# A change to a kernel

A Trainium2 kernel in Tile. Each change is traced through the code before it is run; then its result is given, and at the end why.

## The inputs

From the reference program:

~~~python
D_MODEL = 1024
BATCH = 1
SEQ = 2048
DEPTH = 1
HEAD_DIM = 64
GLA_WIDTH = 3 * D_MODEL // 8
HGRN_WIDTH = 3 * D_MODEL // 8
MLSTM_WIDTH = D_MODEL - GLA_WIDTH - HGRN_WIDTH
GLA_HEADS = GLA_WIDTH // HEAD_DIM
GLA_DK = HEAD_DIM // 2
GLA_GATE_RANK = 16
GLA_GATE_TAU = 16.0
HGRN_HEADS = HGRN_WIDTH // HEAD_DIM
HGRN_DK = HEAD_DIM
MLSTM_HEADS = MLSTM_WIDTH // HEAD_DIM
MLSTM_CONV = 4
D_FF = 4 * D_MODEL
CHUNK = 64
EPS = 1e-6
IN_SPLITS = (GLA_HEADS * GLA_DK, GLA_HEADS * GLA_DK, GLA_WIDTH, GLA_GATE_RANK, GLA_WIDTH,
             HGRN_HEADS * HGRN_DK, HGRN_HEADS * HGRN_DK, HGRN_WIDTH, HGRN_WIDTH,
             2 * MLSTM_WIDTH, MLSTM_WIDTH, MLSTM_HEADS, MLSTM_HEADS, MLSTM_WIDTH)
D_IN = sum(IN_SPLITS)
IN_OFFSETS = tuple(int(o) for o in np.cumsum(IN_SPLITS)[:-1])
kernel_name = 'hybrid_gla_hgrn2_mlstm_adaln_trunk'
_first_inputs = setup_inputs
_narrow_inputs = setup_inputs
~~~

The reference program's inputs, by name, type and shape:

~~~text
x: float32 [1, 2048, 1024]
c: float32 [1, 1024]
w_ada: float32 [1, 1024, 6144]
b_ada: float32 [1, 6144]
norm_mix: float32 [1, 1024]
norm_mlp: float32 [1, 1024]
w_in: float32 [1, 1024, 3736]
gla_w_gate: float32 [1, 16, 192]
gla_b_gate: float32 [1, 192]
gla_norm: float32 [1, 64]
hgrn_lb_logits: float32 [1, 384]
hgrn_norm: float32 [1, 64]
mlstm_conv: float32 [1, 4, 512]
mlstm_gate_b: float32 [1, 8]
mlstm_norm: float32 [1, 256]
w_out: float32 [1, 1024, 1024]
w_ff1: float32 [1, 1024, 4096]
w_ff2: float32 [1, 4096, 1024]
final_norm: float32 [1024]
~~~

## The kernel

This version passes the check below. Parts that the changes do not touch are left out, as marked.

~~~python
import numpy as np
from contextlib import ExitStack
import concourse.bass as bass
from concourse import mybir
F32 = mybir.dt.float32
F32R = mybir.dt.float32r
AF = mybir.ActivationFunctionType
ALU = mybir.AluOpType
AX = mybir.AxisListType
PSUM = bass.MemoryType.PSUM
DRAM = bass.MemoryType.DRAM
P = 128
S = 2048
D = 1024
KT = D // P
TQ = 512
NQ = S // TQ
EPS = 1e-6
NEG = -1e30
GW, HW_, MW = 384, 384, 256
OFF = {}
_o = 0
for _n, _w in (("gq", 192), ("gk", 192), ("gv", 384), ("glow", 16), ("gout", 384),
               ("hq", 384), ("hf", 384), ("hi", 384), ("hout", 384),
               ("mqk", 512), ("mv", 256), ("mi", 4), ("mf", 4), ("mout", 256)):
    OFF[_n] = (_o, _w)
    _o += _w
D_IN = _o
GROUPS = [("f", (("hf", 0, 384),)),
          ("q", (("glow", 0, 16), ("mi", 0, 4), ("mf", 0, 4), ("hq", 0, 384))),
          ("conv", (("mqk", 0, 512),)),
          ("hout", (("hout", 0, 384),)),
          ("gout", (("gout", 0, 384),)),
          ("m", (("mout", 0, 256), ("mv", 0, 256))),
          ("gqk", (("gq", 0, 192), ("gk", 0, 192))),
          ("hi", (("hi", 0, 384),)),
          ("gv", (("gv", 0, 384),))]
GN = [sum(e - b for _, b, e in g) for _, g in GROUPS]
class _K:
    pass
def _chain(gens):
    for g in gens:
        yield from g
def _layout(inp):
    f = lambda n: np.asarray(inp[n])
    a = {}
    x = f("x")[0]
    xt = x.T
    a["xq"] = xt.reshape(KT, P, NQ, TQ).transpose(2, 0, 1, 3)
    a["wada"] = f("w_ada")[0].reshape(KT, P, 6, 4, 256).transpose(2, 3, 1, 0, 4)
    w_in = f("w_in")[0]
    for g, (_, names) in enumerate(GROUPS):
        cols = np.concatenate([w_in[:, OFF[n][0] + b:OFF[n][0] + e] for n, b, e in names], axis=1)
        a[f"wg{g}"] = cols.reshape(KT, P, GN[g]).transpose(1, 0, 2)
    a["wo"] = f("w_out")[0].reshape(KT, P, KT, P).transpose(2, 1, 0, 3)
    a["w1"] = f("w_ff1")[0].reshape(KT, P, 32, P).transpose(2, 1, 0, 3)
    a["w2"] = f("w_ff2")[0].reshape(8, 4, P, 4, 2, P).transpose(0, 3, 2, 4, 1, 5)
    col = lambda v: np.asarray(v).reshape(-1, P).T
    gains = np.concatenate([np.tile(f("gla_norm")[0], 6), np.tile(f("hgrn_norm")[0], 6),
                            f("mlstm_norm")[0]])
    conv = f("mlstm_conv")[0].reshape(4, 4, P).transpose(2, 1, 0).reshape(P, 16)
    a["pc"] = np.concatenate([col(f("c")[0]), col(f("b_ada")[0]), col(f("norm_mix")[0]),
                              col(f("norm_mlp")[0]), col(f("final_norm")), col(gains), conv], axis=1)
    a["lbr"] = f("hgrn_lb_logits")
    a["gateb"] = f("mlstm_gate_b")[0].reshape(2, 4).T
    a["wgate"] = np.concatenate([f("gla_w_gate")[0], f("gla_b_gate")], axis=0)
    a = {k: np.ascontiguousarray(v) for k, v in a.items()}
    j = np.arange(P)
    cst = np.zeros((P, 652), np.float32)
    cst[:, 0:128] = np.eye(P)
    cst[:, 128:256] = 1.0
    cst[:, 256:264] = (j[:, None] // 16 == np.arange(8)[None, :])
    cst[:, 264:392] = np.where(j[:, None] <= j[None, :], 0.0, NEG)
    for pr in range(2):
        cst[:, 392 + pr * 128:520 + pr * 128] = (j[:, None] % 32 == 2 * pr + j[None, :] // 64)
    cst[:, 648:652] = (j[:, None] // 32 == np.arange(4)[None, :])
    a["cst"] = cst
    return a
PC_C, PC_B, PC_NM, PC_NF, PC_FN, PC_G, PC_CV = 0, 8, 56, 64, 72, 80, 88
def trunk(ctx, tc, I, out, stage=9):
    nc = tc.nc
    V, A, G, T = nc.vector, nc.scalar, nc.gpsimd, nc.tensor
    dma = nc.sync.dma_start
    dma_m = G.dma_start
    dma_s = G.dma_start
    pool = lambda name, bufs=1, **k: ctx.enter_context(tc.tile_pool(name=name, bufs=bufs, **k))
    cp = pool("cp")
    dp = pool("dp", space=DRAM)
    psd = pool("psd", 4, space=PSUM)
    psm = pool("psm", 4, space=PSUM)
    mpx, ipx = ExitStack(), ExitStack()
    mpool = lambda name, bufs: mpx.enter_context(tc.tile_pool(name=name, bufs=bufs, side="right"))
    m1 = mpool("m1", 1)
    wp = pool("wp")
    ipool = ipx.enter_context(tc.tile_pool(name="ip", bufs=1))
    cst = cp.tile([P, 652], F32, name="cst")
    dma(out=cst, in_=I["cst"])
    ident = cst[:, 0:128]
    ones = cst[:, 128:256]
    bmask = cst[:, 256:264]
    cmask = cst[:, 264:392]
    pc = cp.tile([P, 104], F32, name="pc")
    dma(out=pc, in_=I["pc"])
    gateb = cp.tile([4, 2], F32, name="gateb")
    dma(out=gateb, in_=I["gateb"])
    wgate = cp.tile([17, 192], F32, name="wgate")
    dma(out=wgate, in_=I["wgate"])
    mod = cp.tile([P, 48], F32, name="mod")
    A1 = cp.tile([P, 16], F32, name="A1")
    cond = cp.tile([P, 8], F32, name="cond")
    epsb = cp.tile([P, 1], F32, name="epsb")
    V.memset(epsb, EPS)
    R = _K()
    R.zq = [dp.tile([TQ, 3, 576], F32, name=f"zq{q}") for q in range(NQ)]
    R.zv = [dp.tile([TQ, 1024], F32, name=f"zv{q}") for q in range(NQ)]
    R.zg = [dp.tile([TQ, 1024], F32, name=f"zg{q}") for q in range(NQ)]
    R.zm = [dp.tile([4, P, TQ], F32, name=f"zm{q}") for q in range(NQ)]
    gm = [cp.tile([P, 2, 128], F32, name=f"gm{i}") for i in range(NQ)]
    for t_ in gm:
        V.memset(t_, 0.0)
    def ahead():
        return tc.high_priority(offset=AHEAD)
    def mm(ps, l, r, start, stop):
        T.matmul(out=ps, lhsT=l, rhs=r, start=start, stop=stop)
    def ln_exp(after):
        with tc.issue_after(after.ins):
            p_ = A.preload_act_table_set("natural_log_exp_and_others")
        return tc.issue_after(p_.ins)
    def split(hi, lo, src):
        A.copy(out=hi, in_=src)
        V.tensor_tensor(out=lo, in0=src, in1=hi.bitcast(F32), op=ALU.subtract)
    def weights(src, n):
        with ahead():
            raw = wp.tile([P, 1024], F32, tag="raw", name="raw", bufs=2)
            r = raw[:, 0:n]
            dma(out=r, in_=src)
            wt = wp.tile([P, 2, 1024], F32R, tag="wt", name="wt", bufs=3)
            split(wt[:, 0, 0:n], wt[:, 1, 0:n], r)
        return wt[:, :, 0:n]
    def ring():
        return wp.tile([P, 2, TQ], F32R, tag="ht", name="ht", bufs=10)
    def m5(shape=(P, TQ)):
        return wp.tile(list(shape), F32, tag="m5", name="m5", bufs=4)
    def stat(tag, bufs):
        return wp.tile([P, TQ], F32, tag=tag, name=tag, bufs=bufs)
    def modulate(hi, lo, src, rs, a_, b_):
        V.scalar_tensor_tensor(out=src, in0=src, scalar=a_, in1=rs, op0=ALU.mult, op1=ALU.mult)
        A.activation(out=hi, in_=src, func=AF.Identity, bias=b_)
        V.scalar_tensor_tensor(out=lo, in0=src, scalar=b_, in1=hi.bitcast(F32), op0=ALU.add, op1=ALU.subtract)
    def sq_acc(sm, src, first):
        if first:
            return A.activation(out=sm, in_=src, func=AF.Square)
        sq = m5()
        last = A.activation(out=sq, in_=src, func=AF.Square)
        V.scalar_tensor_tensor(out=sm, in0=sm, scalar=EPS / 7 * KT, in1=sq, op0=ALU.add, op1=ALU.add)
        return last
    def newton(x, y, t, scale):
        V.tensor_scalar(out=x, in0=x, scalar1=scale, scalar2=EPS, op0=ALU.mult, op1=ALU.add)
        V.tensor_tensor(out=t, in0=y, in1=y, op=ALU.mult)
        V.scalar_tensor_tensor(out=t, in0=t, scalar=-0.5, in1=x, op0=ALU.mult, op1=ALU.mult)
        V.scalar_tensor_tensor(out=y, in0=t, scalar=1.5, in1=y, op0=ALU.add, op1=ALU.mult)
    def rstd(dst, sm, last):
        ps = psd.tile([P, 512], F32, tag="psd", name="ps_ms")
        mm(ps, ones, sm, True, True)
        with ln_exp(last):
            A.activation(out=dst, in_=ps, func=AF.Ln, scale=1.0 / D)
            A.activation(out=dst, in_=dst, func=AF.Exp, scale=-0.5)
        V.tensor_tensor(out=sm, in0=dst, in1=dst, op=ALU.mult)
        V.scalar_tensor_tensor(out=sm, in0=ps, scalar=-0.5 / D, in1=sm, op0=ALU.mult, op1=ALU.mult)
        V.scalar_tensor_tensor(out=dst, in0=sm, scalar=1.5, in1=dst, op0=ALU.add, op1=ALU.mult)
    ada_tags = ["blk", "zt"]
    def ada(m, c, on_pe=False):
        ws = []
        for k in range(0, KT, 2):
            ada_tags.append(ada_tags.pop(0))
            t = m1.tile([P, 2, 256], F32, tag=ada_tags[-1], name="ada_w", bufs=3 if ada_tags[-1] in ("blk", "zt") else 1)
            dma(out=t, in_=I["wada"][m, c, :, k:k + 2, :])
            ws.append(t)
        w = lambda k: ws[k // 2][:, k % 2, :]
        psc = psm.tile([P, 512], F32, tag="psm", name="ps_ada")
        if on_pe:
            for j in range(2):
                for k in range(KT):
                    mm(psc[:, j:j + 1], w(k)[:, 128 * j:128 * j + 128], cond[:, k:k + 1], k == 0, k == KT - 1)
        else:
            acc = m1.tile([P, 256], F32, tag="prod", name="ada_acc")
            V.tensor_scalar(out=acc, in0=w(0), scalar1=cond[:, 0:1], scalar2=None, op0=ALU.mult)
            for k in range(1, KT):
                V.scalar_tensor_tensor(out=acc, in0=w(k), scalar=cond[:, k:k + 1], in1=acc,
                                       op0=ALU.mult, op1=ALU.add)
            yield
            for j in range(2):
                mm(psc[:, j:j + 1], acc[:, 128 * j:128 * j + 128], ones[:, 0:1], True, True)
        o = 8 * m + 2 * c
        V.tensor_tensor(out=mod[:, o:o + 2], in0=psc[:, 0:2], in1=pc[:, PC_B + o:PC_B + o + 2], op=ALU.add)
        if m in (1, 4):
            oa, on = (0, PC_NM) if m == 1 else (8, PC_NF)
            V.scalar_tensor_tensor(out=A1[:, oa + 2 * c:oa + 2 * c + 2], in0=mod[:, o:o + 2], scalar=1.0,
                                   in1=pc[:, on + 2 * c:on + 2 * c + 2], op0=ALU.add, op1=ALU.mult)
        yield
    A.activation(out=cond, in_=pc[:, PC_C:PC_C + 8], func=AF.Sigmoid)
    V.tensor_tensor(out=cond, in0=cond, in1=pc[:, PC_C:PC_C + 8], op=ALU.mult)
    R.sd = [dp.tile([TQ, 576], F32, name=f"sd{q}") for q in range(NQ)]
    R.al = [dp.tile([4, 4, 128], F32, name=f"al{q}") for q in range(NQ)]
    R.zx = [dp.tile([P, KT, TQ], F32, name=f"zx{q}") for q in range(NQ)]
    SH = m1.tile([P, 3, 128], F32, name="SH")
    SG3 = m1.tile([P, 256], F32, name="SG3")
    SG4 = m1.tile([P, 128], F32, name="SG4")
    SC = m1.tile([P, 2, 130], F32, name="SC")
    zero = m1.tile([P, 384], F32R, name="zero")
    vaug = m1.tile([P, 4, 65], F32, name="vaug")
    mcar = m1.tile([4, 1], F32, name="mcar")
    Sd = m1.tile([P, 784], F32, name="Sd")
    for t_ in (SH, SG3, SG4, SC, mcar, Sd):
        G.memset(t_, 0.0)
    G.memset(vaug, 1.0)
    A.activation(out=zero, in_=cst[:, 0:384], func=AF.Copy, scale=0.0)
    def block_pass(q, s):
        c0 = (lambda g: 96 * g + 48 * s) if s < 2 else (lambda g: 384 + 48 * g)
        t = []
        for i in range(3):
            t.append(m1.tile([P, 16, 48], F32, tag="blk", name="blk", bufs=3))
            for g in range(4):
                src = R.zq[q][:, i, c0(g):c0(g) + 48].rearrange("(b t) c -> b t c", t=16)
                dma_m(out=t[i][32 * g:32 * g + 32], in_=src)
        prod = m1.tile([P, 16, 48], F32, tag="prod", name="prod")
        sdt = Sd
        s49 = sdt.rearrange("p (j x) -> p j x", x=49)
        yield
        for d in range(16):
            n = 16 - d
            if d:
                V.tensor_tensor(out=t[1][:, 0:n, :], in0=t[1][:, 0:n, :], in1=t[2][:, d:16, :], op=ALU.mult)
            V.tensor_tensor(out=prod[:, 0:n, :], in0=t[1][:, 0:n, :], in1=t[0][:, d:16, :], op=ALU.mult)
            V.tensor_reduce(out=s49[:, 0:n, d:d + 33:16],
                            in_=prod[:, 0:n, :].rearrange("p j (u c) -> p j u c", c=16),
                            op=ALU.add, axis=AX.X)
            yield 0.15 * n + 0.2
        s48 = sdt[:, 0:768].rearrange("p (j x) -> p j x", x=48)
        for g in range(4):
            o = (6 * g + 3 * s) * 16 if s < 2 else 384 + 48 * g
            dma_m(out=R.sd[q][:, o:o + 48].rearrange("(b j) x -> b j x", j=16), in_=s48[32 * g:32 * g + 32])
        yield
    def gates(q):
        g = gm[q]
        li, y = g[:, 0, :], g[:, 1, :]
        w = lambda n, c=128: m1.tile([P, c], F32, tag="g_" + n, name="g_" + n)
        al, mt, b, be, lf, sm = w("al"), w("mt", 129), w("b"), w("be"), w("lf"), w("sm", 6)
        last = A.activation(out=al, in_=y, func=AF.Abs)
        V.tensor_scalar(out=lf, in0=y, scalar1=0.0, scalar2=None, op0=ALU.min)
# ... lines 251 to 253 left out
        V.tensor_tensor(out=lf, in0=lf, in1=al, op=ALU.subtract)
        V.tensor_tensor_scan(out=b, data0=ones, data1=lf, initial=0.0, op0=ALU.mult, op1=ALU.add)
        V.memset(mt, 0.0)
        for n in range(4):
            r = slice(32 * n, 32 * n + 4)
            V.tensor_copy(out=mt[r, 0:1], in_=mcar if n == 0 else mt[32 * n - 32:32 * n - 28, 128:129])
            V.tensor_tensor_scan(out=mt[r, 1:129], data0=lf[r, :], data1=li[r, :], initial=mt[r, 0:1],
                                 op0=ALU.add, op1=ALU.max)
        V.tensor_copy(out=mcar, in_=mt[96:100, 128:129])
        yield
        V.tensor_tensor(out=al, in0=b, in1=mt[:, 1:129], op=ALU.subtract)
        V.tensor_tensor(out=be, in0=li, in1=b, op=ALU.subtract)
        for n in range(4):
            dma_m(out=R.al[q][n], in_=al[32 * n:32 * n + 4, :])
        ps = psm.tile([P, 512], F32, tag="psm", name="ps_g")
        tr = lambda i, t: T.transpose(out=ps[:, 128 * i:128 * i + 128], in_=t, identity=ident)
        tr(0, be)
        V.tensor_tensor(out=sm[:, 0:1], in0=b[:, 127:128], in1=mt[:, 128:129], op=ALU.subtract)
        V.tensor_tensor(out=sm[:, 1:2], in0=sm[:, 0:1], in1=mt[:, 0:1], op=ALU.add)
        with ln_exp(last):
            A.activation(out=al, in_=al, func=AF.Exp, bias=mt[:, 0:1])
# ... lines 275 to 277 left out
        V.tensor_scalar(out=lf, in0=lf, scalar1=0.125, scalar2=None, op0=ALU.mult)
        V.tensor_scalar(out=sm[:, 2:6], in0=cst[:, 648:652], scalar1=sm[:, 1:2], scalar2=None, op0=ALU.mult)
# ... lines 280 to 282 left out
        gT = m1.tile([P, 4, 4, 4], F32, tag="gT", name="gT", bufs=2)
        V.tensor_copy(out=gT, in_=ps.rearrange("p (i n x) -> p i n x", i=4, n=4)[:, :, :, 0:4])
        ps = psm.tile([P, 512], F32, tag="psm", name="ps_sc")
        for pr in range(2):
            mm(ps[:, 4 * pr:4 * pr + 4], cst[:, 392 + 128 * pr:520 + 128 * pr], sm[:, 2:6], True, True)
        sc = m1.tile([P, 2, 4], F32, tag="sc", name="sc", bufs=2)
        V.tensor_copy(out=sc, in_=ps[:, 0:8].rearrange("p (a c) -> p a c", a=2))
        R.gT, R.sc = gT, sc
        yield
    rows = lambda n: slice(128 * n, 128 * n + 128)
    def load_zt(q, n, L):
        L.zt = []
        for i in range(3):
            t = m1.tile([P, 576], F32, tag="zt", name="zt", bufs=3)
            dma_m(out=t, in_=R.zq[q][rows(n), i])
            L.zt.append(t)
    def load_v(q, n, L):
        L.v = m1.tile([P, 1024], F32, tag="v", name="v")
        dma_m(out=L.v, in_=R.zv[q][rows(n)])
    def load_qk(q, n, L):
        L.qk = m1.tile([P, 4, 128], F32, tag="mqk", name="mqk_t")
        dma_m(out=L.qk, in_=R.zm[q].rearrange("c p t -> p c t")[:, :, rows(n)])
    def load_al(q, n, L):
        L.al = m1.tile([P, 4, 128], F32, tag="alb", name="alb")
        dma_m(out=L.al, in_=R.al[q][n][None].to_broadcast([P, 4, 128]))
    def load_sd(q, n, L):
        L.sd = m1.tile([P, 576], F32, tag="sdt", name="sdt")
        dma_m(out=L.sd, in_=R.sd[q][rows(n)])
    def load_g(q, n, L):
        L.g = m1.tile([P, 1024], F32, tag="gate", name="gate")
        dma_m(out=L.g, in_=R.zg[q][rows(n)])
    def chunk(q, n, L, N):
        nxt = (lambda f: f(q, n + 1, N)) if N else (lambda f: None)
        pt = lambda nm: psm.tile([P, 512], F32, tag="psm", name=nm)
        X = m1.tile([P, 15, 128], F32, tag="X", name="X")
        cs = (0, 128, 256, 384, 448)
        for b4 in range(4):
            ps = pt("ps_t")
            ns = min(4, 15 - 4 * b4)
            for j in range(ns):
                i, ct = divmod(4 * b4 + j, 5)
                T.transpose(out=ps[:, 128 * j:128 * j + 128], in_=L.zt[i][:, cs[ct]:cs[ct] + 128], identity=ident)
            A.copy(out=X[:, 4 * b4:4 * b4 + ns, :], in_=ps[:, 0:128 * ns].rearrange("p (a c) -> p a c", c=128))
            yield
        Q, K, F = X[:, 0:5, :], X[:, 5:10, :], X[:, 10:15, :]
        Tt = m1.tile([P, 640], F32, tag="Tt", name="Tt")
        bl = lambda t, L_: t.rearrange("p a (n h l) -> p (a n) h l", h=2, l=L_)
        V.tensor_tensor(out=Q, in0=Q, in1=F, op=ALU.mult)
        Tl = F.rearrange("p a t -> p (a t)")
# ... lines 332 to 348 left out
        Q128 = m1.tile([P, 5, 128], F32, tag="Q128", name="Q128")
        K128 = m1.tile([P, 5, 128], F32, tag="K128", name="K128")
        t16 = Tl.rearrange("p (n h) -> p n h", h=2)
        Qv, Kv, Q32v = bl(Q, 16), bl(K, 16), bl(Q32, 16)
        K16 = m1.tile([P, 20, 16], F32, tag="K16", name="K16")
        K64 = m1.tile([P, 5, 64], F32, tag="K64", name="K64")
        Q64 = m1.tile([P, 5, 64], F32, tag="Q64", name="Q64")
        A.copy(out=K16, in_=Kv[:, :, 0, :])
        A.copy(out=Q32v[:, :, 0, :], in_=Qv[:, :, 0, :])
        V.tensor_tensor(out=Q32v[:, :, 1, :], in0=Qv[:, :, 1, :],
                        in1=t16[:, :, 0:1].to_broadcast([P, 20, 16]), op=ALU.mult)
        V.tensor_tensor(out=Kv[:, :, 0, :], in0=Kv[:, :, 0, :],
                        in1=t16[:, :, 1:2].to_broadcast([P, 20, 16]), op=ALU.mult)
        T32 = Tt[:, off:off + 20].rearrange("p (a c) -> p a c", c=4)
        V.tensor_tensor(out=Tt[:, off:off + 20], in0=t16[:, :, 0], in1=t16[:, :, 1], op=ALU.mult)
# ... lines 364 to 367 left out
        V.tensor_tensor(out=Tt[:, off:off + 10], in0=t32[:, :, 0], in1=t32[:, :, 1], op=ALU.mult)
        V.tensor_tensor(out=T128, in0=T64[:, :, 0], in1=T64[:, :, 1], op=ALU.mult)
        yield
        sc_ = lambda o, i, t, w: V.tensor_tensor(out=o, in0=i, in1=t.to_broadcast([P, 5, w]), op=ALU.mult)
        sc_(K64[:, :, 0:32], K[:, :, 0:32], T32[:, :, 1:2], 32)
        sc_(Q64[:, :, 32:64], Q32[:, :, 96:128], T32[:, :, 2:3], 32)
# ... lines 374 to 385 left out
        for o in range(2):
            r = slice(64 * o, 64 * o + 64)
            for i in range(2):
                mm(pqk[o][:, 128 * i:128 * i + 128], L.qk[r, 2 + i, :], L.qk[r, i, :], True, True)
        pe = L.al
        for h in range(4):
            V.scalar_tensor_tensor(out=pe[:, h, :], in0=L.al[:, h, :], scalar=gT[0][:, h:h + 1], in1=cmask,
                                   op0=ALU.add, op1=ALU.min)
        with ln_exp(last):
            A.activation(out=pe, in_=pe, func=AF.Exp)
# ... lines 396 to 402 left out
        kw = m1.tile([P, 4, 64], F32, tag="sq", name="kw")
        V.tensor_tensor(out=kw, in0=psk[:, 0:256].rearrange("p (h c) -> p h c", c=64),
                        in1=gT[3][:, :, None].to_broadcast([P, 4, 64]), op=ALU.mult)
        yield
        dsum = m1.tile([P, 12, 16], F32, tag="dsum", name="dsum")
        V.tensor_reduce(out=dsum[:, 0:6, :], in_=L.sd[:, 0:384].rearrange("p (h e t) -> p h t e", e=4, t=16),
                        op=ALU.add, axis=AX.X)
        sg = L.sd[:, 384:576].rearrange("p (h e t) -> p h e t", e=2, t=16)
        V.tensor_tensor(out=dsum[:, 6:12, :], in0=sg[:, :, 0, :], in1=sg[:, :, 1, :], op=ALU.add)
        td = m1.tile([P, 12, 8, 16], F32, tag="tm", name="td")
        for b_ in range(8):
# ... lines 414 to 416 left out
        for pr in range(2):
            mm(psi[:, 130 * pr:130 * pr + 130], L.qk[:, pr, :], SC[:, pr, :], True, True)
        hi_ = m1.tile([P, 4, 65], F32, tag="hi_", name="hi_")
        V.tensor_tensor(out=hi_, in0=psi[:, 0:260].rearrange("p (h c) -> p h c", c=65),
                        in1=gT[1][:, :, None].to_broadcast([P, 4, 65]), op=ALU.mult)
        psv = pt("ps_mv")
        for h in range(4):
            mm(psv[:, 65 * h:65 * h + 65], pe[:, h, :], vaug[:, h, :], True, True)
        V.tensor_tensor(out=hi_, in0=hi_, in1=psv[:, 0:260].rearrange("p (h c) -> p h c", c=65), op=ALU.add)
        psu = pt("ps_mu")
        for pr in range(2):
            mm(psu[:, 130 * pr:130 * pr + 130], kw[:, 2 * pr:2 * pr + 2, :].rearrange("p h c -> p (h c)"),
               vaug[:, 2 * pr:2 * pr + 2, :].rearrange("p h c -> p (h c)"), True, True)
        for h in range(4):
            pr, r, c = h // 2, slice(64 * (h % 2), 64 * (h % 2) + 64), 65 * (h % 2)
            V.scalar_tensor_tensor(out=SC[r, pr, c:c + 65], in0=SC[r, pr, c:c + 65],
                                   scalar=sc[r, pr, n:n + 1], in1=psu[r, 130 * pr + c:130 * pr + c + 65],
                                   op0=ALU.mult, op1=ALU.add)
        yield
        nxt(load_qk)
        nxt(load_al)
        st = m1.tile([P, 56], F32, tag="st40", name="st40")
        den, mu, ss, rs = st[:, 0:4], st[:, 4:8], st[:, 8:24], st[:, 24:40]
        V.scalar_tensor_tensor(out=den, in0=hi_[:, :, 64], scalar=-1.0, in1=hi_[:, :, 64],
                               op0=ALU.mult, op1=ALU.max)
        V.tensor_tensor(out=den, in0=den, in1=gT[2], op=ALU.max)
        V.reciprocal(out=den, in_=den)
        h_ = hi_[:, :, 0:64]
        V.tensor_tensor(out=h_, in0=h_, in1=den[:, :, None].to_broadcast([P, 4, 64]), op=ALU.mult)
        V.tensor_reduce(out=mu, in_=h_, op=ALU.add, axis=AX.X)
        V.tensor_scalar(out=mu, in0=mu, scalar1=1.0 / 64, scalar2=None, op0=ALU.mult)
        V.tensor_tensor(out=h_, in0=h_, in1=mu[:, :, None].to_broadcast([P, 4, 64]), op=ALU.subtract)
        sq = m1.tile([P, 6, 64], F32, tag="sq", name="sq")
        A.activation(out=sq[:, 0:4, :], in_=h_, func=AF.Square)
        V.tensor_reduce(out=ss[:, 12:16], in_=sq[:, 0:4, :], op=ALU.add, axis=AX.X)
        yield
        heads = [(h // 2, 64 * (h % 2), 64) for h in range(6)] + \
                [(3, 32 * h, 32) for h in range(4)] + [(4, 64 + 32 * h, 32) for h in range(2)]
        at_of = {}
        for hs in ((0, 2, 4), (1, 3, 5), (6,), (7,), (8, 10), (9, 11)):
# ... lines 457 to 459 left out
            r = slice(r0, r0 + kk)
            mm(ps[:, 0:128 * nh], zero[r, 0:128], zero[r, 0:128 * nh], True, False)
            for j, hd in enumerate(hs):
                ct = heads[hd][0]
                o = 128 * j
                mm(ps[0:64, o + 64:o + 128], K64[r, ct, :], Q64[r, ct, :], False, False)
                for a in (0, 64):
                    mm(ps[a:a + 32, o + a + 32:o + a + 64], K[r, ct, a:a + 32], Q32[r, ct, a + 32:a + 64],
                       False, False)
                for b_ in range(4):
                    a = 32 * b_
                    mm(ps[a:a + 16, o + a + 16:o + a + 32], K16[r, 4 * ct + b_],
                       Q[r, ct, a + 16:a + 32], False, j == nh - 1)
            at = td[:, hs[0]:hs[-1] + 1:2].rearrange("p a b c -> p a (b c)")
            V.tensor_tensor(out=at, in0=ps[:, 0:128 * nh].rearrange("p (a c) -> p a c", a=nh), in1=at, op=ALU.add)
            for hd in hs:
                at_of[hd] = td[:, hd].rearrange("p b c -> p (b c)")
            yield
        ps1, ps2 = pt("ps_k1"), pt("ps_k2")
        ku = m1.tile([P, 640], F32, tag="ku", name="ku")
        for ct in range(5):
            T.transpose(out=(ps1[:, 128 * ct:128 * ct + 128] if ct < 4 else ps2[:, 0:128]), in_=K128[:, ct, :],
                        identity=ident)
        A.copy(out=ku[:, 0:512], in_=ps1)
# ... lines 484 to 486 left out
        for pr in range(3):
            mm(poh[:, 128 * pr:128 * pr + 128], Q128[:, pr, :], SH[:, pr, :], True, False)
            for h in (2 * pr, 2 * pr + 1):
                mm(poh[:, 64 * h:64 * h + 64], at_of[h], L.v[:, 384 + 64 * h:448 + 64 * h], False, h == 2 * pr + 1)
        psu = pt("ps_uh")
        for pr in range(3):
            mm(psu[:, 128 * pr:128 * pr + 128], ku[:, 128 * pr:128 * pr + 128],
               L.v[:, 384 + 128 * pr:512 + 128 * pr], True, True)
        for h in range(6):
            pr, r, c = h // 2, slice(64 * (h % 2), 64 * (h % 2) + 64), 64 * (h % 2)
            V.scalar_tensor_tensor(out=SH[r, pr, c:c + 64], in0=SH[r, pr, c:c + 64], scalar=T128[r, pr:pr + 1],
                                   in1=psu[r, 128 * pr + c:128 * pr + c + 64], op0=ALU.mult, op1=ALU.add)
        sq = m1.tile([P, 6, 64], F32, tag="sq", name="sq")
        A.activation(out=sq, in_=poh[:, 0:384].rearrange("p (h c) -> p h c", c=64), func=AF.Square)
        V.tensor_reduce(out=ss[:, 6:12], in_=sq, op=ALU.add, axis=AX.X)
# ... lines 502 to 520 left out
        sq = m1.tile([P, 6, 64], F32, tag="sq", name="sq")
        last = A.activation(out=sq, in_=pog[:, 0:384].rearrange("p (h c) -> p h c", c=64), func=AF.Square)
        V.tensor_reduce(out=ss[:, 0:6], in_=sq, op=ALU.add, axis=AX.X)
# ... lines 524 to 530 left out
    def chunk_out(q, n, L):
        pt = lambda nm: psm.tile([P, 512], F32, tag="psm", name=nm)
        poh, pog, h_, rs = L.parts
        hv = lambda t, o, k: t[:, o:o + 64 * k].rearrange("p (h c) -> p h c", c=64)
        mx = m1.tile([P, 1024], F32, tag="tm", name="mx")
# ... lines 536 to 541 left out
        V.tensor_tensor(out=hv(mx, 768, 4), in0=h_, in1=rs[:, 12:16, None].to_broadcast([P, 4, 64]), op=ALU.mult)
        V.tensor_tensor(out=mx, in0=mx, in1=L.g, op=ALU.mult)
# ... lines 544 to 557 left out
    def both(a, b):
        its = [a, b]
        while its:
            for g in list(its):
                try:
                    yield next(g)
                except StopIteration:
                    its.remove(g)
    def mix(q):
        Ls = [_K() for _ in range(4)]
        for f in (load_zt, load_qk, load_v):
            f(q, 0, Ls[0])
        yield from gates(q)
        load_al(q, 0, Ls[0])
        load_sd(q, 0, Ls[0])
        tail = iter(())
        for n in range(4):
            yield from both(chunk(q, n, Ls[n], Ls[n + 1] if n < 3 else None), tail)
            tail = chunk_out(q, n, Ls[n])
        yield from tail
    PASSES = ((0, 0), (0, 1), (1, 0))
    hist = cp.tile([P, 4, 3], F32, name="hist")
    V.memset(hist, 0.0)
    lb = ipool.tile([P, 2, 384], F32, name="lb")
    glT = ipool.tile([17, TQ], F32, name="glT")
    V.memset(glT, 1.0)
    def lower_bound():
        lbw = m1.tile([P, 384], F32, tag="prod", name="lbw")
        dma(out=lbw, in_=I["lbr"].to_broadcast([P, 384]))
        V.tensor_tensor(out=lbw, in0=lbw, in1=lbw, op=ALU.subtract)
        A.activation(out=lbw, in_=lbw, func=AF.Exp)
        V.reciprocal(out=lb[:, 1, :], in_=lbw)
        V.tensor_tensor(out=lbw, in0=lbw, in1=lb[:, 1, :], op=ALU.mult)
        V.tensor_tensor(out=lb[:, 0, :], in0=lbw, in1=lbw, op=ALU.subtract)
        V.tensor_scalar(out=lb[:, 1, :], in0=lb[:, 0, :], scalar1=-1.0, scalar2=1.0, op0=ALU.mult, op1=ALU.add)
    def load_x(q, k):
        xk = m5()
        dma(out=xk, in_=I["xq"][q, k])
        return xk
    def h_stats(xs):
        sm = stat("sm", 2)
        for k in range(KT):
            last = sq_acc(sm, xs(k), k == 0)
        rs = stat("rs", 1)
        rstd(rs, sm, last)
        return rs
    def h_k(k, xk, rs):
        ht = ring()
        modulate(ht[:, 0], ht[:, 1], xk, rs, A1[:, k:k + 1], mod[:, k:k + 1])
        return ht
    def inproj(q, hts, nxt):
        zq, zv, zg = R.zq[q], R.zv[q], R.zg[q]
        st_ = lambda n, tag="st", bufs=3: ipool.tile([P, n], F32, tag=tag, name=tag, bufs=bufs)
        def silu(out, src):
            A.activation(out=out, in_=src, func=AF.Sigmoid)
            V.tensor_tensor(out=out, in0=src, in1=out, op=ALU.mult)
        def conv(ct, src):
# ... lines 615 to 618 left out
            y = st_(512)
            cw = lambda t: pc[:, PC_CV + 4 * ct + t:PC_CV + 4 * ct + t + 1]
            A.activation(out=y, in_=raw[:, 0:512], func=AF.Copy, scale=cw(0))
            for t in range(1, 4):
                V.scalar_tensor_tensor(out=y, in0=raw[:, t:t + 512], scalar=cw(t), in1=y,
                                       op0=ALU.mult, op1=ALU.add)
            A.activation(out=raw[:, 0:512], in_=y, func=AF.Sigmoid)
            V.tensor_tensor(out=y, in0=y, in1=raw[:, 0:512], op=ALU.mult)
            dma_s(out=R.zm[q][ct], in_=y)
        def evac(kind, ti, ps, n):
# ... lines 629 to 632 left out
            if kind == "f":
# ... lines 634 to 636 left out
                V.tensor_tensor(out=s_, in0=s_, in1=lb[:, 1, :], op=ALU.mult)
                V.tensor_tensor(out=s_, in0=s_, in1=lb[:, 0, :], op=ALU.add)
                V.tensor_tensor(out=k_, in0=k_, in1=lb[:, 1, :], op=ALU.mult)
                dma_s(out=zq[r, 2, 0:384], in_=s_)
                dma_s(out=zq[r, 1, 0:384], in_=k_)
            elif kind == "q":
                silu(s_[:, 0:384], ps[:, 24:408])
                V.tensor_copy(out=s_[:, 384:408], in_=ps[:, 0:24])
                gate_in(q, ti, s_[:, 384:408])
                dma_s(out=zq[r, 0, 0:384], in_=s_[:, 0:384])
            elif kind == "gqk":
                A.activation(out=s_[:, 0:192], in_=ps[:, 0:192], func=AF.Copy, scale=float(32 ** -0.5))
                A.copy(out=s_[:, 192:384], in_=ps[:, 192:384])
                dma_s(out=zq[r, 0:2, 384:576], in_=s_.rearrange("p (a c) -> p a c", a=2))
            elif kind == "m":
                A.activation(out=s_[:, 0:256], in_=ps[:, 0:256], func=AF.Sigmoid)
                A.copy(out=s_[:, 256:512], in_=ps[:, 256:512])
                dma_s(out=zg[r, 768:1024], in_=s_[:, 0:256])
                dma_s(out=zv[r, 768:1024], in_=s_[:, 256:512])
            elif kind in ("hi", "gv"):
                A.copy(out=s_, in_=ps[:, 0:n])
                o = 384 if kind == "hi" else 0
                dma_s(out=zv[r, o:o + n], in_=s_)
            else:
                if kind == "hout":
                    A.activation(out=s_, in_=ps[:, 0:n], func=AF.Sigmoid)
                else:
                    silu(s_, ps[:, 0:n])
                o = 384 if kind == "hout" else 0
                dma_s(out=zg[r, o:o + n], in_=s_)
        def part(g, c0, n, ps, kk):
            kind = GROUPS[g][0]
            w = weights(I[f"wg{g}"][:, 2 * kk:2 * kk + 2, c0:c0 + n], 2 * n).rearrange("p a (k n) -> p a k n", k=2)
            for ti in range(len(ps)):
                for k2 in range(2):
                    k = 2 * kk + k2
                    t = slice(128 * ti, 128 * ti + 128)
                    for i, (a, b) in enumerate(PASSES):
                        first, fin = k == 0 and i == 0, k == KT - 1 and i == 2
                        if kind == "conv":
                            mm(ps[ti], w[:, b, k2, t], hts[k][:, a, :], first, fin)
                        else:
                            mm(ps[ti][:, :n], hts[k][:, a, t], w[:, b, k2, :], first, fin)
                if kk == 3:
# ... lines 681 to 684 left out
        banks = lambda n, pl=psd, tag="psd": [pl.tile([P, 512], F32, tag=tag, name="ps_ip") for _ in range(n)]
# ... lines 686 to 689 left out
        for g, items in enumerate(work):
            last = g == len(GROUPS) - 1 and q < NQ - 1
            if last:
                rs = nxt.pop()
            pss = [banks(nb, pl, tag) for _, _, _, nb, pl, tag in items]
            for kk in range(4):
                if last and kk == 1:
                    nxt.extend([h_k(k, load_x(q + 1, k), rs) for k in range(2)])
                for it, ps in zip(items, pss):
                    part(it[0], it[1], it[2], ps, kk)
                if g == 3 and kk == 0 and q < NQ - 1:
                    nxt.append(h_stats(lambda k: load_x(q + 1, k)))
                yield
            if GROUPS[g][0] == "q":
                gla_gate(q)
        if last:
            nxt.extend([h_k(k, load_x(q + 1, k), rs) for k in range(2, KT)])
    def gate_in(q, ti, sm):
        r = slice(32 * ti, 32 * ti + 4)
        ps = psm.tile([P, 512], F32, tag="psm", name="ps_gt")
        T.transpose(out=ps[0:16, 0:128], in_=sm[:, 0:16], identity=ident)
        T.transpose(out=ps[0:4, 128:256], in_=sm[:, 16:20], identity=ident)
        T.transpose(out=ps[0:4, 256:384], in_=sm[:, 20:24], identity=ident)
        A.copy(out=glT[0:16, 128 * ti:128 * ti + 128], in_=ps[0:16, 0:128])
        for i in range(2):
            V.tensor_scalar(out=gm[q][r, i, :], in0=ps[0:4, 128 + 128 * i:256 + 128 * i],
                            scalar1=gateb[:, i:i + 1], scalar2=None, op0=ALU.add)
    def gla_gate(q):
        ga = [ipool.tile([P, 2, 192], F32, tag="st", name="ga", bufs=3) for _ in range(2)]
        gn = [ipool.tile([P, 2, 192], F32, tag="cvr", name="gn", bufs=2) for _ in range(2)]
        for tp in range(2):
            ps = psm.tile([P, 512], F32, tag="psm", name="ps_gl")
            for ti in range(2):
                t = 2 * tp + ti
                mm(ps[:, 192 * ti:192 * ti + 192], glT[:, 128 * t:128 * t + 128], wgate, True, True)
            pv = ps[:, 0:384].rearrange("p (a c) -> p a c", a=2)
            last = A.activation(out=ga[tp], in_=pv, func=AF.Abs)
# ... lines 727 to 736 left out
    R.x1 = [dp.tile([P, KT, TQ], F32, name=f"x1{q}") for q in range(NQ)]
    def outproj_in(q):
        mt = []
        for c in range(KT):
            raw = m5()
            dma(out=raw, in_=R.zx[q][:, c, :])
            mt.append(ring())
            split(mt[c][:, 0], mt[c][:, 1], raw)
        return mt
    def outproj(q, mt, rate):
        sm = stat("sm", 2)
        for dt in range(KT):
            xr = load_x(q, dt)
            w = weights(I["wo"][dt].rearrange("p c n -> p (c n)"), 1024)
            ps = psd.tile([P, 512], F32, tag="psd", name="ps_op")
            for c in range(KT):
                for i, (a, b) in enumerate(PASSES):
                    mm(ps, w[:, b, 128 * c:128 * c + 128], mt[c][:, a], c == 0 and i == 0, c == KT - 1 and i == 2)
                if c % 2:
                    pump(1.3, rate)
            with ahead():
                V.scalar_tensor_tensor(out=xr, in0=ps, scalar=mod[:, 16 + dt:17 + dt], in1=xr,
                                       op0=ALU.mult, op1=ALU.add)
                last = sq_acc(sm, xr, dt == 0)
                dma(out=R.x1[q][:, dt, :], in_=xr)
        return sm, last
    def ffn_in(q, sm, last):
        rs = stat("rs", 1)
        rstd(rs, sm, last)
        h2 = []
        for k in range(KT):
            t = m5()
            dma(out=t, in_=R.x1[q][:, k, :])
            h2.append(ring())
            modulate(h2[k][:, 0], h2[k][:, 1], t, rs, A1[:, 8 + k:9 + k], mod[:, 24 + k:25 + k])
        return h2
    def f1(fp, h2, ft):
        w = weights(I["w1"][ft].rearrange("p c n -> p (c n)"), 1024)
        hd = fp.tile([P, 2, TQ], F32R, tag="hd", name="hd", bufs=5)
        ps = psd.tile([P, 512], F32, tag="psd", name="ps_f1")
        for k in range(KT):
            for i, (a, b) in enumerate(PASSES):
                mm(ps, w[:, b, 128 * k:128 * k + 128], h2[k][:, a], k == 0 and i == 0, k == KT - 1 and i == 2)
            if k % 2:
                pump(1.3, RATE[1])
# ... lines 782 to 788 left out
    def f2(fp, hds, b, acc, sm, hook=None):
        rate = RATE[1] if hook is None else 0.0
        for dp_ in range(4):
            w = weights(I["w2"][b, dp_].rearrange("p d f n -> p (d f n)"), 1024)
            for d in range(2):
                dt = 2 * dp_ + d
                ps = psd.tile([P, 512], F32, tag="psd", name="ps_f2")
                for f in range(4):
                    for i, (a, c) in enumerate(PASSES):
                        o = 512 * d + 128 * f
                        mm(ps, w[:, c, o:o + 128], hds[f][:, a, :], f == 0 and i == 0, f == 3 and i == 2)
                    if f % 2:
                        pump(1.3, rate)
                with ahead():
                    V.scalar_tensor_tensor(out=acc[:, dt, :], in0=ps, scalar=mod[:, 40 + dt:41 + dt],
                                           in1=acc[:, dt, :], op0=ALU.mult, op1=ALU.add)
                    if b == 7:
                        last = sq_acc(sm, acc[:, dt, :], dt == 0)
                if hook and dt == 0:
                    hook()
        return last if b == 7 else None
    def final(q, acc, sm, last):
        rs = stat("rs", 1)
        rstd(rs, sm, last)
        for dt in range(KT):
            V.scalar_tensor_tensor(out=acc[:, dt, :], in0=acc[:, dt, :],
                                   scalar=pc[:, PC_FN + dt:PC_FN + dt + 1], in1=rs,
                                   op0=ALU.mult, op1=ALU.mult)
            if dt % 4 == 3:
                dma(out=out[q, :, dt - 3:dt + 1, :], in_=acc[:, dt - 3:dt + 1, :])
    prog = _K()
    prog.ready, prog.blocks, prog.mixed, prog.nb, prog.nm = 0, 0, 0, 0, 0
    def all_blocks():
        for q in range(NQ):
            for s_ in range(3):
                for c in block_pass(q, s_):
                    prog.nb += 1
                    yield c
            prog.blocks = q + 1
    def all_mixes():
        for q in range(NQ):
            for c in mix(q):
                prog.nm += 1
                yield c
            prog.mixed = q + 1
    bg_, mg = all_blocks(), all_mixes()
    credit = [0.0]
    NB, NM = 54, 110
    def step():
        can_b = prog.blocks < prog.ready
        can_m = prog.mixed < prog.blocks
        if can_b and can_m:
            can_m = (prog.nb - NB) / NB >= prog.nm / NM
        g = mg if can_m else bg_ if can_b else None
        if g is None:
            return 1e9
        c = next(g, None)
        return 0.8 if c is None else c
    def pump(us, rate):
        credit[0] = min(credit[0] + us * rate, 8.0)
        while credit[0] > 0:
            credit[0] -= step()
            if credit[0] < -1e6:
                credit[0] = 0.0
    def finish(q):
        while prog.mixed <= q:
            step()
    xs = []
    for tag, n in (("X", 3), ("tm", 3), ("v", 2)):
        t = m1.tile([P, n, TQ], F32, tag=tag, name="x0")
        for i in range(n):
            dma(out=t[:, i, :], in_=I["xq"][0, len(xs)])
            xs.append(t[:, i, :])
    rs = h_stats(lambda k: xs[k])
    hts = []
    ada_tags[:] = ["blk", "zt", "mqk", "alb", "sdt", "Q128", "K128", "ku", "Tt"] + ["blk", "zt"] * 2
    def start(c):
        g1 = ada(1, c)
        next(g1)
        for _ in _chain((ada(0, c, True), g1)):
            pass
    start(0)
    bg = [ada(m, c) for m in (2, 4, 3, 5) for c in range(4)]
    bg = _chain(bg)
    for q in range(NQ):
        nxt = []
        it = inproj(q, hts, nxt)
        n = 0
        while True:
            if q == 0 and n < 4:
                hts += [h_k(k, xs[k], rs) for k in (2 * n, 2 * n + 1)]
                if n == 2:
                    lower_bound()
            elif q == 0:
                next(bg, None)
            if next(it, it) is it:
                break
            if q == 0 and n < 3:
                start(n + 1)
            elif n == 3:
                ada_tags[:] = ["blk", "zt"]
            n += 1
        if q == 0:
            for _ in bg:
                pass
        hts = nxt
        prog.ready = q + 1
        if stage == 1:
            return R
    ipx.close()
    fp = ctx.enter_context(tc.tile_pool(name="fp", bufs=1))
    finish(0)
    sm = outproj(0, outproj_in(0), RATE[1])
    h2 = ffn_in(0, *sm)
    for q in range(NQ):
        acc = fp.tile([P, KT, TQ], F32, tag="acc", name="acc")
        for k in range(0, KT, 4):
            dma(out=acc[:, k:k + 4, :], in_=R.x1[q][:, k:k + 4, :])
        hds = [f1(fp, h2, ft) for ft in range(4)]
        for b in range(7):
            nh = [f1(fp, h2, 4 * b + 4)]
            f2(fp, hds, b, acc, None)
            nh += [f1(fp, h2, 4 * b + 4 + i) for i in range(1, 4)]
            hds = nh
        nx = []
        hook = None
        if q < NQ - 1:
            finish(q + 1)
            sm1 = outproj(q + 1, outproj_in(q + 1), RATE[2])
            hook = lambda: nx.append(ffn_in(q + 1, *sm1))
        sm = stat("sm", 2)
        last = f2(fp, hds, 7, acc, sm, hook)
        final(q, acc, sm, last)
        if nx:
            h2 = nx[0]
    mpx.close()
    return R
RATE = (0.6, 0.42, 0.2)
AHEAD = 60
_OUT_SHAPE = (4, P, KT, TQ)
def kernel(**inputs):
    import concourse.bacc as _bacc
    import concourse.tile as _tile
    from concourse.bass_utils import run_bass_kernel_spmd as _run
    nc = _bacc.Bacc("TRN2", target_bir_lowering=False, num_devices=1)
    arrays = _layout(inputs)
    I = {n: nc.dram_tensor(n, a.shape, mybir.dt.from_np(a.dtype), kind="ExternalInput").ap()
         for n, a in arrays.items()}
    out = nc.dram_tensor("out", _OUT_SHAPE, F32, kind="ExternalOutput").ap()
# ... lines 938 to 941 left out
    o = r.results[0]["out"]
    return np.ascontiguousarray(o.transpose(0, 3, 2, 1).reshape(1, S, D))
~~~

## The check

Each version is built for the chip and then run in the instruction-level simulator with its race detector on. The run must end, and the outputs must be finite and agree with the reference within bounds. A version can fail by a data race, a semaphore race, a deadlock, NaN or inf, wrong values, a read of memory that it has not written, or a refusal by the build. The simulator fills memory that was never written with NaN and refuses most reads of bytes that still belong to an earlier tile. Tile gives a tile its slot at its first write; tiles of one tag take their slots in the order in which the code first writes them, while other ready work may be reordered; a deadlock over slots is found when the kernel is built.

## Change 1, to the kernel above

~~~diff
--- before.py
+++ after.py
@@ -47,7 +47,7 @@
     x = f("x")[0]
     xt = x.T
     a["xq"] = xt.reshape(KT, P, NQ, TQ).transpose(2, 0, 1, 3)
-    a["wada"] = f("w_ada")[0].reshape(KT, P, 6, 4, 256).transpose(2, 3, 1, 0, 4)
+    a["wada"] = f("w_ada")[0].reshape(KT, P, 6, 2, 512).transpose(2, 3, 1, 0, 4)
     w_in = f("w_in")[0]
     for g, (_, names) in enumerate(GROUPS):
         cols = np.concatenate([w_in[:, OFF[n][0] + b:OFF[n][0] + e] for n, b, e in names], axis=1)
@@ -168,35 +168,38 @@
         V.tensor_tensor(out=sm, in0=dst, in1=dst, op=ALU.mult)
         V.scalar_tensor_tensor(out=sm, in0=ps, scalar=-0.5 / D, in1=sm, op0=ALU.mult, op1=ALU.mult)
         V.scalar_tensor_tensor(out=dst, in0=sm, scalar=1.5, in1=dst, op0=ALU.add, op1=ALU.mult)
-    ada_tags = ["blk", "zt"]
-    def ada(m, c, on_pe=False):
+    ada_tags = []
+    def ada(m, o, n, on_pe=False):
+        h, o_ = divmod(o, 512)
+        kn = 512 // n
         ws = []
-        for k in range(0, KT, 2):
+        for k in range(0, KT, kn):
             ada_tags.append(ada_tags.pop(0))
-            t = m1.tile([P, 2, 256], F32, tag=ada_tags[-1], name="ada_w", bufs=3 if ada_tags[-1] in ("blk", "zt") else 1)
-            dma(out=t, in_=I["wada"][m, c, :, k:k + 2, :])
+            t = m1.tile([P, kn, n], F32, tag=ada_tags[-1], name="ada_w", bufs=3 if ada_tags[-1] in ("blk", "zt") else 1)
+            dma(out=t, in_=I["wada"][m, h, :, k:k + kn, o_:o_ + n])
             ws.append(t)
-        w = lambda k: ws[k // 2][:, k % 2, :]
+        w = lambda k: ws[k // kn][:, k % kn, :]
         psc = psm.tile([P, 512], F32, tag="psm", name="ps_ada")
+        nt = n // P
         if on_pe:
-            for j in range(2):
+            for j in range(nt):
                 for k in range(KT):
                     mm(psc[:, j:j + 1], w(k)[:, 128 * j:128 * j + 128], cond[:, k:k + 1], k == 0, k == KT - 1)
         else:
-            acc = m1.tile([P, 256], F32, tag="prod", name="ada_acc")
+            acc = m1.tile([P, 512], F32, tag="prod", name="ada_acc")[:, 0:n]
             V.tensor_scalar(out=acc, in0=w(0), scalar1=cond[:, 0:1], scalar2=None, op0=ALU.mult)
             for k in range(1, KT):
                 V.scalar_tensor_tensor(out=acc, in0=w(k), scalar=cond[:, k:k + 1], in1=acc,
                                        op0=ALU.mult, op1=ALU.add)
             yield
-            for j in range(2):
+            for j in range(nt):
                 mm(psc[:, j:j + 1], acc[:, 128 * j:128 * j + 128], ones[:, 0:1], True, True)
-        o = 8 * m + 2 * c
-        V.tensor_tensor(out=mod[:, o:o + 2], in0=psc[:, 0:2], in1=pc[:, PC_B + o:PC_B + o + 2], op=ALU.add)
+        d = 8 * m + o // P
+        V.tensor_tensor(out=mod[:, d:d + nt], in0=psc[:, 0:nt], in1=pc[:, PC_B + d:PC_B + d + nt], op=ALU.add)
         if m in (1, 4):
-            oa, on = (0, PC_NM) if m == 1 else (8, PC_NF)
-            V.scalar_tensor_tensor(out=A1[:, oa + 2 * c:oa + 2 * c + 2], in0=mod[:, o:o + 2], scalar=1.0,
-                                   in1=pc[:, on + 2 * c:on + 2 * c + 2], op0=ALU.add, op1=ALU.mult)
+            oa, on = (o // P, PC_NM + o // P) if m == 1 else (8 + o // P, PC_NF + o // P)
+            V.scalar_tensor_tensor(out=A1[:, oa:oa + nt], in0=mod[:, d:d + nt], scalar=1.0,
+                                   in1=pc[:, on:on + nt], op0=ALU.add, op1=ALU.mult)
         yield
     A.activation(out=cond, in_=pc[:, PC_C:PC_C + 8], func=AF.Sigmoid)
     V.tensor_tensor(out=cond, in0=cond, in1=pc[:, PC_C:PC_C + 8], op=ALU.mult)
@@ -862,13 +865,13 @@
     rs = h_stats(lambda k: xs[k])
     hts = []
     ada_tags[:] = ["blk", "zt", "mqk", "alb", "sdt", "Q128", "K128", "ku", "Tt"] + ["blk", "zt"] * 2
-    def start(c):
-        g1 = ada(1, c)
+    def start(o, n, on_pe=True):
+        g1 = ada(1, o, n)
         next(g1)
-        for _ in _chain((ada(0, c, True), g1)):
+        for _ in _chain((ada(0, o, n, on_pe), g1)):
             pass
-    start(0)
-    bg = [ada(m, c) for m in (2, 4, 3, 5) for c in range(4)]
+    start(0, 256)
+    bg = [ada(m, o, 512) for m in (2, 4, 3, 5) for o in (0, 512)]
     bg = _chain(bg)
     for q in range(NQ):
         nxt = []
@@ -879,12 +882,13 @@
                 hts += [h_k(k, xs[k], rs) for k in (2 * n, 2 * n + 1)]
                 if n == 2:
                     lower_bound()
-            elif q == 0:
+            elif q == 0 and n % 2 == 0:
                 next(bg, None)
             if next(it, it) is it:
                 break
-            if q == 0 and n < 3:
-                start(n + 1)
+            if q == 0 and n == 0:
+                start(256, 256)
+                start(512, 512, False)
             elif n == 3:
                 ada_tags[:] = ["blk", "zt"]
             n += 1
~~~

### Trace

1. Hunks in order.
 - `_layout`: `wada` becomes [6, 2, 128, 8, 512] instead of [6, 4, 128, 8, 256].
 - `ada`: takes an offset `o` and width `n`. Weight tiles are [P, kn, n] on the rotating `ada_tags`; `acc` is a 512-wide tile on tag "prod", sliced to `n`; `psc` stays on tag "psm"; indices into `mod`, `pc` and `A1` are recomputed.
 - `start`: gains `n` and `on_pe`. `bg` holds eight generators of width 512.
 - Loop: `next(bg, None)` on even `n` only; at `n == 0`, `start(256, 256)` and `start(512, 512, False)`.

2. Layout and DMA. Column 1024m + 512h + x of `w_ada` lands at [m, h, p, k, x]. For o=0, n=256: h=0, o_=0, kn=2, and the slice `0:256` of k pairs matches [P, 2, 256]. For o=256: h=0, o_=256, slice 256:512. For o=512, n=512: h=1, o_=0, kn=1, slice 0:512, tile [P, 1, 512]. `w(k) = ws[k // kn][:, k % kn, :]` gives `ws[7][:, 0, :]` at k=7, and `ws` has 8 entries. Shapes and data agree.

3. Output indices. With m=1, o=512, nt=4: d=12, so `mod[:, 12:16]` is written from `psc[:, 0:4]` and `pc[:, 20:24]`. `oa=4`, `on=60`, so `A1[:, 4:8]` is written. With m=4, o=512: d=36, oa=12, on=68. With m=0, o=256, n=256: d=2, nt=2. All of `mod` 0..47 is covered by the two `start` widths for m=0,1 and by `bg` for m=2..5.

4. Are `A1` and `mod` written before `h_k` reads them? At n=0, k=0,1 is served by `start(0, 256)`. After that trip's `next(it, it)`, the two further starts cover columns 2..7. At n=1 k=2,3; at n=2 k=4,5; at n=3 k=6,7. All are written earlier in the code. `bg` is drained by `for _ in bg: pass` at the end of q=0, before any use of m=2..5.

5. Space. Weight tiles hold 512 floats in every case; the smallest rotating tags, "mqk" and "alb", are [P, 4, 128] = 512 floats. "prod" is sized by `block_pass` at 768 floats, so a 512-wide `acc` adds nothing.

6. Can eight weight tiles deadlock on six slots after `ada_tags[:] = ["blk", "zt"]`? Tiles 0, 2, 4, 6 take "blk" with 3 bufs. Tile 6 needs tile 0 released, and tile 0's only reader is `V.tensor_scalar(out=acc, in0=w(0), ...)`, which needs only DMA 0 and the "prod" slot. In `bg` each generator's two segments run back to back, so the former `acc` has its matmuls earlier in the code. The vector instruction can go ahead of the waiting DMA, and the slot comes free. No cycle there.

7. Now "prod", which has one slot (`m1` has bufs 1, and `ada_acc` names none). In `start(o, n, on_pe)`: `g1 = ada(1, o, n)`, `next(g1)`, then `_chain((ada(0, o, n, on_pe), g1))`. For `start(0, 256)` and `start(256, 256)`, `on_pe` is True: `ada(0)` takes the branch that writes only `psc`, never "prod". While `g1` is suspended at its first `yield`, its `acc` holds the slot and nobody asks for it. That closes.

8. For `start(512, 512, False)` the code order is different:
 - a) `next(g1)`: DVE writes acc1 (tag "prod", slot 0), eight instructions, then `yield`. No reader of acc1 has been written yet.
 - b) `ada(0, 512, 512, False)`: the else branch creates acc0 on "prod", first written by `V.tensor_scalar(out=acc, ...)`.
 - c) After its yield: four `mm(psc[:, j:j + 1], acc[...], ones[:, 0:1], True, True)` write psc0 from acc0, then `mod[:, 4:8]`.
 - d) Only then `g1` resumes: four matmuls write psc1 from acc1, then `mod[:, 12:16]` and `A1[:, 4:8]`.

 acc0's first write needs the only "prod" slot, so it needs acc1 released. acc1 is released after its last accessors, the matmuls of d).

9. Could the scheduler simply bring the matmuls of d) forward? Their data, acc1 and `ones`, are ready. Their output psc1 is a tile of tag "psm". `psc = psm.tile(...)` is called for psc1 first, but the slot is taken at the first write, and in code order psc0's first write, in c), precedes psc1's, in d). Tiles of one tag are first written in that order. So d) cannot precede c)'s first matmul, although "psm" has 4 bufs and a bank may be free.

10. The chain of waits: acc0's `tensor_scalar` waits for release of acc1; that waits for the matmuls into psc1; those wait for psc0's first write; that reads acc0. The chain returns to its start. No other engine breaks it: acc0 has no second "prod" slot, and its writer is the only source of psc0's operand. It does not depend on timing or DMA order, since every link is a data dependency, a slot dependency or the order of first writes within one tag.

11. Remaining places. `lbw` on "prod" at n==2 follows completed starts, so it adds no second open holder. The [P, n] operands of the vector instructions lie in SBUF from partition 0. Each psc column is one `True, True` matmul in the else branch, and on PE the columns' groups are finished one after another, so no partial sum is open when the next start flag clears the bank's bits, as the Trainium skill's PSUM page describes. Lines left out of `inproj` do not call `ada`.

12. Weighing. Indices, layout and slot rotation hold. The one fault is `start(512, 512, False)`, where two "prod" accumulators are open with one slot and the "psm" order prevents the release. It is certain on every schedule and is expected to be met when the kernel is built, before any value can be wrong. Forecast: a deadlock over slots.

Verdict before the run: it deadlocks (chance of passing: 5 in 100).

### Result

The version deadlocked.

~~~text
DeadlockException: Deadlock detected!
Tile cvr_668 (needed by I-669, InstTensorCopy from kernel.py::619) is waiting for a slot of tag 'cvr' (without tag= or offset=, a tile's tag is its name) of pool 'ip' (bufs=2); all of that tag's slots are held by cvr_632, cvr_650.
Tile g_mt_7585 (needed by I-7597, InstMemset from kernel.py::259) is waiting for a slot of tag 'g_mt' (without tag= or offset=, a tile's tag is its name) of pool 'm1' (bufs=1); all of that tag's slots are held by g_mt_3494.
Tile ada_acc_400 (needed by I-401, InstTensorScalarPtr from kernel.py::190) is waiting for a slot of tag 'prod' of pool 'm1' (bufs=1); all of that tag's slots are held by ada_acc_374.
Tile ada_w_684 (needed by I-685, InstDMACopy from kernel.py::179) is waiting for a slot of tag 'blk' of pool 'm1' (bufs=3); all of that tag's slots are held by ada_w_383, ada_w_387, ada_w_680.
Tile ada_w_686 (needed by I-687, InstDMACopy from kernel.py::179) is waiting for a slot of tag 'zt' of pool 'm1' (bufs=3); all of that tag's slots are held by ada_w_385, ada_w_389, ada_w_682.
Tile wt_623 (needed by I-624, InstTensorCopy from kernel.py::130) is waiting for a slot of tag 'wt' (without tag= or offset=, a tile's tag is its name) of pool 'wp' (bufs=3); all of that tag's slots are held by wt_498, wt_527, wt_558.
Tile raw_739 (needed by I-740, InstDMACopy from kernel.py::136) is waiting for a slot of tag 'raw' (without tag= or offset=, a tile's tag is its name) of pool 'wp' (bufs=2); all of that tag's slots are held by raw_621, raw_710.
Tile m5_2060 (needed by I-2061, InstDMACopy from kernel.py::598) is waiting for a slot of tag 'm5' (without tag= or offset=, a tile's tag is its name) of pool 'wp' (bufs=4); all of that tag's slots are held by m5_1932, m5_1938, m5_2048, m5_2054.
If the tiles on a line above must be live at the same time, raise bufs= for their tag or give some of them another tag.
  line 942, in kernel: with _tile.TileContext(nc) as tc:
~~~

## Trying a fix

Steps 8 to 10 found this fault. The message's "prod" line shows it: `ada_acc_400` (acc0, I-401, `kernel.py::190`) waits for the one slot held by `ada_acc_374` (acc1). With `on_pe` False, `g1` must finish its matmuls before `ada(0, ...)` begins.

~~~diff
--- before.py
+++ after.py
@@ -869,5 +869,6 @@
         g1 = ada(1, o, n)
         next(g1)
-        for _ in _chain((ada(0, o, n, on_pe), g1)):
+        g0 = ada(0, o, n, on_pe)
+        for _ in _chain((g0, g1) if on_pe else (g1, g0)):
             pass
     start(0, 256)
~~~

For `start(512, 512, False)` the matmuls that read acc1 now precede acc0's first write and psc0's, so "prod" comes free and the "psm" order agrees. The two starts on PE keep their order, and no tile grows. A second fault could still hide in the eight-tile rotation of `bg` over six slots, or in left-out PSUM banks of `inproj`; the printed order shows no cycle there, so passing is likely. Chance of passing: 90 in 100.

The patched version passed the check.

The run confirms that the exchanged order ends the wait and that no second deadlock over slots lay behind it; the rotation of `bg` feared in the forecast passed too. It was not run on a chip. The patch cures the fault for the check and adds no order beyond what one slot asks. It gives up having acc0's vector work written before acc1's matmuls.

## Why change 1 failed

The deciding rule is the one stated with the check: tiles of one tag are first written in code order, so matmuls whose data are ready may still not pass the first write of an earlier tile of their tag. That half of the cycle follows from the rule and is not printed as a wait of its own. Before the change, every `ada(0, c, True)` ran on the PE branch, so no second accumulator on "prod" was asked for while `g1` was suspended.

On a chip. The build stops while the instructions are being ordered, so no program exists and nothing reaches a chip.

The trace in hindsight. Step 8 decided it: it wrote out the order in which the two generators run and saw the second accumulator asked for before any reader of the first. Step 7 had shown why the starts with `on_pe` True escape. Step 9's link over "psm" rests on the stated first-write rule, since the message prints no "psm" wait. Step 6 left the weight slots without a cycle, and the passing run bears that out: the patched version keeps the eight-tile rotation as it was, so the printed waits on "blk" and "zt" were a queue behind the "prod" cycle.

To carry over. When a change makes a second generator use a one-slot tag, list the code order of each write and last read across the yields: a generator suspended with its tile unread must be resumed before another asks for that slot, or its reads must not have to wait behind a first write that itself needs that slot.
